# A change to a kernel

A Trainium2 kernel in Tile. Each change is traced through the code before it is run; then its result is given, and at the end why.

## The inputs

From the reference program:

~~~python
D_MODEL = 1024
BATCH = 1
SEQ = 512
DEPTH = 2
N_MIXERS = 2
NORM_EPS = 1e-6
D_RNN = 128 * round(4 * D_MODEL / (3 * 128))
LRU_BLOCKS = 16
LRU_BLOCK = D_RNN // LRU_BLOCKS
LRU_C = 8.0
CONV_WIDTH = 4
FOX_HEADS = 16
FOX_HEAD_DIM = D_MODEL // FOX_HEADS
QUERY_BLOCK = 128
PEER_HEADS = 8
PEER_KEYS = 128
PEER_EXPERTS = PEER_KEYS * PEER_KEYS
PEER_TOPK = 16
PEER_QDIM = 256
PEER_HALF = PEER_QDIM // 2
TOKEN_CHUNK = 128
kernel_name = 'hybrid_rglru_fox_peer_adaln'
~~~

The reference program's inputs, by name, type and shape:

~~~text
x: float32 [1, 512, 1024]
c: float32 [1, 1024]
l0_mix_norm_g: float32 [1024]
l0_mix_mod_w: float32 [1024, 3072]
l0_mix_mod_b: float32 [3072]
l0_lru_in_w: float32 [1024, 2816]
l0_lru_conv_w: float32 [4, 1408]
l0_lru_conv_b: float32 [1408]
l0_lru_ra_w: float32 [16, 88, 88]
l0_lru_ra_b: float32 [1408]
l0_lru_ri_w: float32 [16, 88, 88]
l0_lru_ri_b: float32 [1408]
l0_lru_lambda: float32 [1408]
l0_lru_out_w: float32 [1408, 1024]
l0_ffn_norm_g: float32 [1024]
l0_ffn_mod_w: float32 [1024, 3072]
l0_ffn_mod_b: float32 [3072]
l0_peer_q_w: float32 [1024, 2048]
l0_peer_subkey1: float32 [8, 128, 128]
l0_peer_subkey2: float32 [8, 128, 128]
l0_peer_u: float32 [16384, 1024]
l0_peer_v: float32 [16384, 1024]
l1_mix_norm_g: float32 [1024]
l1_mix_mod_w: float32 [1024, 3072]
l1_mix_mod_b: float32 [3072]
l1_fox_in_w: float32 [1024, 4112]
l1_fox_f_b: float32 [16]
l1_fox_q_norm_g: float32 [64]
l1_fox_k_norm_g: float32 [64]
l1_fox_out_w: float32 [1024, 1024]
l1_ffn_norm_g: float32 [1024]
l1_ffn_mod_w: float32 [1024, 3072]
l1_ffn_mod_b: float32 [3072]
l1_peer_q_w: float32 [1024, 2048]
l1_peer_subkey1: float32 [8, 128, 128]
l1_peer_subkey2: float32 [8, 128, 128]
l1_peer_u: float32 [16384, 1024]
l1_peer_v: float32 [16384, 1024]
~~~

## The kernel

This version passes the check below. Parts that the changes do not touch are left out, as marked.

~~~python
import itertools
import concourse.bass as bass
import concourse.tile as tile
from concourse import mybir
F32 = mybir.dt.float32
F32R = mybir.dt.float32r
BF = mybir.dt.bfloat16
F16 = mybir.dt.float16
I32 = mybir.dt.int32
U32 = mybir.dt.uint32
AF = mybir.ActivationFunctionType
OP = mybir.AluOpType
AX = mybir.AxisListType
PSUM = bass.MemoryType.PSUM
S = 512
# ... lines 16 to 31 left out
NEG = -3.0e38
# ... lines 33 to 61 left out
def setup(tc, ctx, g, x, c, out):
# ... lines 63 to 70 left out
    g.work = ctx.enter_context(pool(tc, name="work", bufs=2))
# ... lines 72 to 78 left out
    ji = offsets(g, g.work)
# ... lines 80 to 88 left out
def offsets(g, pool):
    ji = pool.tile([128, 128], I32, name="ji", tag="ji", bufs=1)
    g.nc.gpsimd.iota(ji, pattern=[[1, 128]], base=0, channel_multiplier=-1)
    return ji
# ... lines 93 to 98 left out
def x_loads(g, queue):
    g.xguard = pool(g.tc, name="xp", bufs=1, side="right")
    xp = g.xguard.__enter__()
    g.X = []
    g.xnext = g.outs.pop(0)
    for t in range(TC):
        xt = xp.tile([128, D], F32, name=f"x{t}")
        queue.dma_start(xt, g.xdram[t * 128:(t + 1) * 128, :])
        g.X.append(xt)
        yield
def store_x(g, t, half=None):
    ds = slice(0, D) if half is None else slice(half * 512, half * 512 + 512)
    g.tc.keep_in_program_order(g.nc.scalar.dma_start(g.xnext[t * 128:(t + 1) * 128, ds], g.X[t][:, ds]))
# ... lines 112 to 133 left out
        raw, bufs = self.g.wraw, 2
# ... lines 135 to 172 left out
def mod_gen(g, pool, mwT, sub, rows, bufs=2, pin=True, queue=None, ring=None, unit=1.2):
# ... lines 174 to 181 left out
    for k, r in enumerate(rows):
        wf = got.pop(0)
        dot = g.small.tile([128, 1], F32, name="mdot", tag="mdot")
        i = nc.vector.scalar_tensor_tensor(wf, wf, 1.0, g.sc, op0=OP.mult, op1=OP.mult, accum_out=dot)
        if pin:
            g.tc.keep_in_program_order(i)
        if KD <= r < 2 * KD:
            nc.vector.tensor_scalar(dot, dot, sub.b[:, r:r + 1], 1.0, op0=OP.add, op1=OP.add)
# ... lines 190 to 195 left out
def mod_pool(g, pool, mwT, sub, rows, bufs):
    nc = g.nc
    V, A, P = nc.vector, nc.scalar, nc.gpsimd
    pin = g.tc.keep_in_program_order
    if any(KD <= r < 2 * KD for r in rows):
        bg = pool.tile([128, KD], F32, name="mbg", tag="mbg", bufs=1)
        V.scalar_tensor_tensor(bg, sub.b[:, KD:2 * KD], 1.0, sub.g, op0=OP.add, op1=OP.mult)
    def summed(r, wf):
        dot = pool.tile([128, 1], F32, name="qdot", tag="qdot", bufs=4)
        pin(A.activation(wf, wf, AF.Copy, accum_out=dot))
        if KD <= r < 2 * KD:
            A.activation(sub.cols[r], dot, AF.Identity, scale=sub.g[:, r - KD:r - KD + 1], bias=bg[:, r - KD:r - KD + 1])
        else:
            A.activation(sub.cols[r], dot, AF.Identity, bias=sub.b[:, r:r + 1])
# ... lines 210 to 249 left out
def norm_first(g, mwT, sub):
    tc, nc = g.tc, g.nc
    V, A, T = nc.vector, nc.scalar, nc.tensor
# ... lines 253 to 257 left out
    with pool(tc, name="mw0", bufs=10) as mw, pool(tc, name="nw", bufs=2) as nw, \
# ... lines 259 to 282 left out
        V.scalar_tensor_tensor(bg, sub.b[:, KD:2 * KD], 1.0, sub.g, op0=OP.add, op1=OP.mult)
# ... lines 284 to 289 left out
        def dot(r):
            wf = rows.pop(r).rearrange("p a b -> p (a b)")
            d = nw.tile([128, 1], F32, name="dot", tag="dot", bufs=4)
            pin(V.scalar_tensor_tensor(wf, wf, 1.0, g.sc, op0=OP.mult, op1=OP.mult, accum_out=d))
            def column():
                if r < KD:
                    pin(A.activation(cols[r], d, AF.Identity, bias=sub.b[:, r:r + 1]))
                else:
                    k = r - KD
                    pin(A.activation(cols[r], d, AF.Identity, scale=sub.g[:, k:k + 1], bias=bg[:, k:k + 1]))
# ... lines 300 to 323 left out
        def finish(k):
            hk = nw.tile([128, S], F32, name="hk", tag="hk")
            pin(A.activation(hk, xt[k], AF.Identity, scale=cols[KD + k], bias=cols[k]))
# ... lines 327 to 350 left out
def normed_rows(g, nw, t, bufs=3):
    nc = g.nc
    V, A = nc.vector, nc.scalar
    X = g.X[t]
# ... lines 355 to 357 left out
    for i in range(2):
        A.activation(xn[:, half[i]], X[:, half[i]], AF.Square, scale=D ** -0.5, accum_out=ss[:, i:i + 1])
    ms = nw.tile([128, 1], F32, name="ms", tag="ms")
    V.tensor_scalar(ms, ss[:, 0:1], ss[:, 1:2], EPS, op0=OP.add, op1=OP.add)
    rs = nw.tile([128, 1], F32, name="rs", tag="rs")
    g.tc.keep_in_program_order(nc.gpsimd.tensor_tensor(rs, ms, g.mhalf, op=OP.pow))
    for i in range(2):
        V.tensor_scalar(xn[:, half[i]], X[:, half[i]], rs, None, op0=OP.mult)
    return xn
def squares(g, t, i):
# ... lines 368 to 372 left out
    g.tc.keep_in_program_order(g.nc.scalar.activation(xn[:, half], g.X[t][:, half], AF.Square, scale=D ** -0.5,
                                                      accum_out=ss[:, i:i + 1]))
def root(g, t):
    _, ss, ms, rs = g.rown[t]
    pin = g.tc.keep_in_program_order
    pin(g.nc.vector.tensor_scalar(ms, ss[:, 0:1], ss[:, 1:2], EPS, op0=OP.add, op1=OP.add))
    pin(g.nc.gpsimd.tensor_tensor(rs, ms, g.mhalf, op=OP.pow))
def scaled(g, t):
    xn, rs = g.rown[t][0], g.rown[t][3]
    for i in range(2):
        half = slice(i * D // 2, (i + 1) * D // 2)
        g.tc.keep_in_program_order(g.nc.vector.tensor_scalar(xn[:, half], g.X[t][:, half], rs, None, op0=OP.mult))
def norm(g, cols, ffn):
    tc, nc = g.tc, g.nc
    V, A, T = nc.vector, nc.scalar, nc.tensor
# ... lines 388 to 390 left out
    with pool(tc, name="hw", bufs=2) as nw, pool(tc, name="nps1", bufs=1, space=PSUM) as psum:
        if ffn:
            tc.keep_in_program_order(A.activation(g.spare[:, 0:1], g.mhalf, AF.Gelu))
        def finish(k, src, cs, act):
            n = cs.stop - cs.start
            hk = nw.tile([128, n], F32, name="hk", tag=f"hk{n}")
            A.activation(hk.rearrange("p (t c) -> p t c", c=128), src, AF.Identity, scale=cols[KD + k], bias=cols[k])
# ... lines 398 to 463 left out
def add_gated(g, t, cs, ps, grow):
    nc = g.nc
    n = cs.stop - cs.start
    tmp = g.work.tile([128, 512], F32, name="gt", tag="gt")
    pin = g.tc.keep_in_program_order
    pin(nc.vector.tensor_mul(tmp[:, :n], ps, grow[:, cs]))
    return lambda: pin(nc.vector.tensor_add(g.X[t][:, cs], g.X[t][:, cs], tmp[:, :n]))
# ... lines 471 to 526 left out
    def tile(self, *a, **k):
        self.n += 1
        return self.pools[(self.n - 1) % len(self.pools)].tile(*a, **k)
# ... lines 530 to 554 left out
def lru(g, h, head, conv, bias, lam, during, grow_fn, after):
    tc, nc = g.tc, g.nc
    V, A = nc.vector, nc.scalar
    with pool(tc, name="lruy", bufs=1) as ly:
# ... lines 559 to 561 left out
        with pool(tc, name="lru", bufs=1) as lp, pool(tc, name="lruw", bufs=2) as lw:
# ... lines 563 to 565 left out
            nc.sync.dma_start(gb, bias)
# ... lines 567 to 575 left out
            A.activation(th, az, AF.Tanh, scale=0.5)
            V.tensor_scalar(den, th, 3.0, None, op0=OP.add)
            V.reciprocal(den, den)
            V.tensor_scalar(u, th, -1.0, 1.0, op0=OP.mult, op1=OP.add)
# ... lines 580 to 589 left out
            with pool(tc, name="lps2", bufs=2, space=PSUM) as psum2:
# ... lines 591 to 594 left out
                def gates(chunks):
                    sg, T, m = {}, {}, {}
                    for o in chunks:
                        gh, gl = g.stream.take()
                        ins = [i for i in (o - 1, o, o + 1) if 0 <= i < NR]
                        for w in range(2):
# ... lines 601 to 607 left out
                            A.activation(sg[o, w], ps, AF.Tanh, scale=0.5, bias=gb[:, w, o:o + 1])
                    for o in chunks:
                        r = sg[o, 0]
                        T[o] = lw.tile([128, S], F32, name="T", tag="T")
                        A.activation(T[o], r, AF.Tanh, scale=sp2[:, o:o + 1], bias=sp2[:, o:o + 1])
                        A.activation(r, r, AF.Exp, scale=sp4[:, o:o + 1], bias=sp4[:, o:o + 1])
                    for o in chunks:
                        m[o] = lw.tile([128, S], F32, name="m", tag="m")
                        tc.keep_in_program_order(A.activation(m[o], T[o], AF.Sqrt, scale=0.25))
                    for o in chunks:
                        a, i_ = sg[o, 0], sg[o, 1]
                        V.scalar_tensor_tensor(m[o], a, 1.0, m[o], op0=OP.add, op1=OP.mult)
                        V.scalar_tensor_tensor(i_, i_, 1.0, xc[o], op0=OP.add, op1=OP.mult)
                        V.tensor_mul(m[o], m[o], i_)
                        hs = T[o]
                        V.tensor_tensor_scan(hs, a, m[o], 0.0, op0=OP.mult, op1=OP.add)
                        V.tensor_mul(hs, hs, ge[o])
                        split(g, yhi[:, o, :], ylo[:, o, :], hs)
                for j in range(NR):
# ... lines 627 to 631 left out
                    A.activation(xc[j], ps, AF.Identity, scale=cv[:, j, 3:4], bias=cv[:, j, 4:5])
                    for k in (2, 1, 0):
                        V.scalar_tensor_tensor(xc[j], xp[:, k:k + S], cv[:, j, k:k + 1], xc[j],
                                               op0=OP.mult, op1=OP.add)
# ... lines 636 to 661 left out
def atanh2(g, out, u, u2):
    V = g.nc.vector
    V.tensor_mul(u2, u, u)
    n = 8
    V.tensor_scalar(out, u2, 2.0 / (2 * n + 1), 2.0 / (2 * n - 1), op0=OP.mult, op1=OP.add)
    for k in range(n - 2, -1, -1):
        V.tensor_mul(out, out, u2)
        V.tensor_scalar(out, out, 2.0 / (2 * k + 1), None, op0=OP.add)
# ... lines 670 to 697 left out
def peer(g, norm_fn, u, v, grow_fn, query_rows, nq, last_rows, nd, cost):
    tc, nc = g.tc, g.nc
    V, A, T = nc.vector, nc.scalar, nc.tensor
# ... lines 701 to 706 left out
    with pool(tc, name="pk", bufs=1) as pk:
# ... lines 708 to 757 left out
        def search(hd):
# ... lines 759 to 762 left out
            for i in range(8):
                n = ROWN[i]
                V.tensor_tensor(cand[:, :, ROWO[i]:ROWO[i] + n], v2[:, :, 0:n],
                                v1[:, :, i:i + 1].to_broadcast([128, TC, n]), op=OP.add)
            V.tensor_tensor(cand[:, :, ROWO[8]:NCAND], v1[:, :, 8:16],
                            v2[:, :, 0:1].to_broadcast([128, TC, 8]), op=OP.add)
# ... lines 769 to 828 left out
        def fold(x, n, last):
            while n > 2:
                V.tensor_tensor(x[:, 0:n // 2, :], x[:, 0:n:2, :], x[:, 1:n:2, :], op=OP.add)
                n //= 2
            a, b = (x[:, i, :].rearrange("p (h k) -> p h k", h=PH) for i in range(2))
            V.tensor_tensor(last, a, b, op=OP.add)
# ... lines 835 to 875 left out
        def weights():
            ex = env["exp"] = rs.tile([128, TC, PH, TOPK], F32, name="exps")
            V.tensor_tensor(ex, top, top[:, :, :, 0:1].to_broadcast([128, TC, PH, TOPK]), op=OP.subtract)
            A.activation(ex, ex, AF.Exp)
            gs = env["sum"] = rs.tile([128, TC, PH], F32, name="sums")
            V.tensor_reduce(gs, ex, axis=AX.X, op=OP.add)
            V.reciprocal(gs, gs)
        def route(t):
# ... lines 884 to 891 left out
            if t >= nd - 1:
                ei = (pk if t >= nd else rt).tile([128, 128], I32, name="ei", tag="ei" if t >= nd else "back")
                V.scalar_tensor_tensor(ei, e[0], float(PK), e[1], op0=OP.mult, op1=OP.add)
                e.append(ei)
            yield RS * 1.1
        def looked_up(t, pu, pw, psum):
# ... lines 898 to 907 left out
            def fetch(j):
# ... lines 909 to 919 left out
                nc.gpsimd.indirect_dma_start(out=r, out_offset=None, in_=u,
                                             in_offset=bass.IndirectOffsetOnAxis(ap=eix[:, j:j + 1], axis=0))
# ... lines 922 to 930 left out
            for j in range(XT):
# ... lines 932 to 937 left out
                pin(V.scalar_tensor_tensor(r, r, 1.0, hn, op0=OP.mult, op1=OP.mult, accum_out=act[:, j:j + 1]))
# ... lines 939 to 950 left out
            V.tensor_reduce(most[own], back[own], axis=AX.X, op=OP.max, apply_absolute_value=True)
# ... lines 952 to 976 left out
        def dense_gates(t, pu, pw, psum, todo):
# ... lines 978 to 998 left out
            def products(n, p2, pg):
                st = pw.tile([128, 128, 16], F32, name="st", tag="st", bufs=3)
                for q in range(4):
# ... lines 1002 to 1010 left out
                    A.activation(st[:, :, q * 4:q * 4 + 4], gps.rearrange("p t e -> p e t"), AF.Copy, scale=1.0 / GSCALE)
# ... lines 1012 to 1037 left out
        def gathered(t, out):
# ... lines 1039 to 1041 left out
            def fetch(src, j):
                rows = env["gat"].tile([128, D], F32, name="rows", tag="gat")
                i = nc.gpsimd.indirect_dma_start(out=rows, out_offset=None, in_=src,
                                                 in_offset=bass.IndirectOffsetOnAxis(ap=ei[:, j:j + 1], axis=0))
# ... lines 1046 to 1053 left out
            for j in range(128):
                r = ahead.pop(0)
                tc.keep_in_program_order(
                    V.scalar_tensor_tensor(r, r, 1.0, hn, op0=OP.mult, op1=OP.mult, accum_out=act[:, j:j + 1]))
# ... lines 1058 to 1062 left out
            for j in range(128):
# ... lines 1064 to 1069 left out
                else:
                    i = V.scalar_tensor_tensor(acc, r, w, acc, op0=OP.mult, op1=OP.add)
# ... lines 1072 to 1114 left out
        with pool(tc, name="vw", bufs=2) as vw, pool(tc, name="vps", bufs=2, space=PSUM) as psum:
# ... lines 1116 to 1192 left out
            for t in range(TC - 1, -1, -1):
# ... lines 1194 to 1199 left out
                for d in range(2):
# ... lines 1201 to 1204 left out
                    add = add_gated(g, t, ds, acc[t][d] if t < nd else rest[t - nd][0][:, ds], env["grow"])
                    if t:
                        add()
                        if g.outs:
                            squares(g, t, d)
                    else:
                        late.append(add)
                for d, add in enumerate(late):
                    add()
                    if not g.outs:
                        store_x(g, t, d)
                if not g.outs:
                    if t:
                        store_x(g, t)
                elif t:
                    if t < TC - 1:
                        scaled(g, t + 1)
                    root(g, t)
                    if t == 1:
                        g.stream.more(1)
            g.order = range(TC - 1, -1, -1)
def log_sigmoid(g, lp, z, n):
    V, A = g.nc.vector, g.nc.scalar
    a, b, c, d = (lp.tile([n, S], F32, name=f"ls{i}", tag=f"ls{i}") for i in range(4))
    A.activation(a, z, AF.Abs)
    A.activation(a, a, AF.Tanh, scale=0.5)
    V.tensor_scalar(b, a, 3.0, None, op0=OP.add)
    V.reciprocal(b, b)
    V.tensor_scalar(a, a, -1.0, 1.0, op0=OP.mult, op1=OP.add)
    V.tensor_mul(a, a, b)
    atanh2(g, c, a, b)
    V.tensor_scalar(d, z, 0.0, None, op0=OP.min)
    V.tensor_sub(d, d, c)
    return d
def fox_plan(wqk, wv, wf, wog, out_w):
    blk = (KD, 128)
    vp = out_plan(wv, KD)
    plan = vp[:KD // 4] + [(wf, blk, 1)] + vp[KD // 4:] + [(wog[j], blk, 1) for j in range(LATE)]
    plan += [(wqk[j], blk, 2) for j in range(KD)] + [(wog[j], blk, 1) for j in range(LATE, KD)]
    return plan + out_plan(out_w, KD)
def fox(g, norm_fn, fb, qg, kg, during, grow_fn, after):
    tc, nc = g.tc, g.nc
    V, A, T = nc.vector, nc.scalar, nc.tensor
    cx = g.dram.tile([FH, 2, 4, S], F32R, name="cx")
    with pool(tc, name="foxy", bufs=1) as fy:
        y = fy.tile([128, KD, S], F32, name="y")
        eguard = pool(tc, name="eps", bufs=2, space=PSUM)
        eps = eguard.__enter__()
        order = list(g.order)
        with pool(tc, name="fox", bufs=1) as fp:
            steps = norm_fn()
            hhi, hlo = h = next(steps)
            vt = fp.tile([128, TC, D], F32, name="vt")
            def values(half, own, psum, ws, between=None):
                acc = {t: psum.tile([128, 512], F32, name="vacc", tag="vacc", bufs=2) for t in own}
                for i in range(KD // 2):
                    if len(ws) == i:
                        ws.append(g.stream.take(0))
                    whi, wlo = ws[i]
                    if between and i == 2:
                        between()
                    for k in (2 * i, 2 * i + 1):
                        for t in own:
                            ts = slice(t * 128, (t + 1) * 128)
                            T.matmul(acc[t], hhi[:, k, ts], whi[:, k % 2, :], start=(k == 0), stop=False)
                            T.matmul(acc[t], hhi[:, k, ts], wlo[:, k % 2, :], start=False, stop=False)
                            T.matmul(acc[t], hlo[:, k, ts], whi[:, k % 2, :], start=False, stop=(k == KD - 1))
                for t in own:
                    A.activation(vt[:, t, half * 512:half * 512 + 512], acc[t], AF.Copy, scale=0.5)
            ws = []
            values(0, order[:2], eps, ws, lambda: next(steps))
            for _ in steps:
                pass
            qgc = fp.tile([128, 1], F32, name="qgc")
            nc.sync.dma_start(qgc, qg)
            kgc = fp.tile([128, 1], F32, name="kgc")
            nc.sync.dma_start(kgc, kg)
            V.tensor_scalar(qgc, qgc, FE ** -0.5, None, op0=OP.mult)
            fbc = fp.tile([FH, 1], F32, name="fbc")
            nc.sync.dma_start(fbc, fb)
            sel = fp.tile([128, 128 + NU * 4 - 2], F32, name="sel")
            V.memset(sel, 0.0)
            for hd in range(2):
                r = NU * 4 - 2 + hd
                V.memset(sel[hd * 64:hd * 64 + 64, r:r + 1], 1.0)
            def chosen(i, u):
# ... lines 1291 to 1298 stand in the diff
                ps = psum.tile([128, S], F32, name="pacc", tag="acc")
                wf, = g.stream.take()
                for k in range(KD):
                    for x in h:
                        T.matmul(ps, wf[:, k, :], x[:, k, :], start=(k == 0 and x is hhi), stop=(k == KD - 1 and x is hlo))
                z = ff.tile([FH, S], F32, name="z")
                A.activation(z, ps[32:32 + FH], AF.Copy)
                V.scalar_tensor_tensor(z, ps[:FH], fbc, z, op0=OP.add, op1=OP.add)
                lf = log_sigmoid(g, ff, z, FH)
                one = ff.tile([FH, S], F32, name="one")
                V.tensor_tensor(one, z, z, op=OP.is_equal)
                cum = ff.tile([FH, S], F32, name="cum")
                V.tensor_tensor_scan(cum, one, lf, 0.0, op0=OP.mult, op1=OP.add)
                oner = ff.tile([FH, S], F32R, name="oner")
                V.tensor_copy(oner, one)
                ch = ff.tile([FH, S], F32R, name="ch")
                cl = ff.tile([FH, S], F32R, name="cl")
                split(g, ch, cl, cum)
                nch = ff.tile([FH, S], F32R, name="nch")
                ncl = ff.tile([FH, S], F32R, name="ncl")
                V.tensor_scalar(nch, ch, -1.0, None, op0=OP.mult)
                V.tensor_scalar(ncl, cl, -1.0, None, op0=OP.mult)
                for side, rows in enumerate(((oner, oner, ch, cl), (nch, ncl, oner, oner))):
                    for i, r in enumerate(rows):
                        tc.keep_in_program_order(nc.gpsimd.dma_start(cx[:, side, i, :], r))
                for i in range(2):
                    for u in range(NU):
                        ps = psum.tile([128, 128], F32, name="selps", tag="selps", bufs=2)
                        T.transpose(ps, chosen(i, u), g.ident)
                        A.activation(selT[:, i, u, :], ps, AF.Copy)
                ws = []
                values(1, order[:2], eps, ws)
                values(1, order[2:], psum, ws)
            eguard.__exit__(None, None, None)
            with pool(tc, name="foxw", bufs=2) as fw, \
                    pool(tc, name="fps", bufs=2, space=PSUM) as psum:
                def heads_norm(parts):
                    n = S // NU
                    ss = psum.tile([128, n], F32, name="ssq", tag="n", bufs=1)
                    raw = []
                    for i, gc in enumerate(parts):
                        ps = proj_t(g, psum, h)
                        sq = fw.tile([128, S], F32, name="sq", tag="sq", bufs=1)
                        A.activation(sq, ps, AF.Square)
                        r = fw.tile([128, S], F32, name="raw", tag=f"raw{i}")
                        A.activation(r, ps, AF.Copy, scale=gc)
                        for u in range(NU):
                            T.matmul(ss, chosen(i, u), sq[:, u * n:(u + 1) * n], start=(i == 0 and u == 0),
                                     stop=(i == 1 and u == NU - 1))
                        raw.append(r)
                    V.tensor_scalar(ss, ss, 1.0 / FE, EPS, op0=OP.mult, op1=OP.add)
                    V.reciprocal(ss, ss)
                    A.activation(ss, ss, AF.Sqrt)
                    rh = fw.tile([128, n], F32R, name="rh", tag="rh", bufs=1)
                    rl = fw.tile([128, n], F32R, name="rl", tag="rl", bufs=1)
                    split(g, rh, rl, ss)
                    out = []
                    for i, r in enumerate(raw):
                        b = psum.tile([128, S], F32, name="rsb", tag="n", bufs=1)
                        for u in range(NU):
                            us = slice(u * n, (u + 1) * n)
                            T.matmul(b[:, us], selT[:, i, u, :], rh, start=True, stop=False)
                            T.matmul(b[:, us], selT[:, i, u, :], rl, start=False, stop=True)
                        V.tensor_mul(r, r, b)
                        out.append(r)
                    return out
                def gate(j):
                    if j < LATE:
                        A.activation(y[:, j, :], proj_t(g, psum, h), AF.Tanh, scale=0.5)
                    else:
                        sg = fw.tile([128, S], F32, name="sg", tag="sq", bufs=1)
                        A.activation(sg, proj_t(g, psum, h), AF.Tanh, scale=0.5)
                        V.scalar_tensor_tensor(y[:, j, :], sg, 1.0, y[:, j, :], op0=OP.add, op1=OP.mult)
                bg = Background(*during(fw))
                for j in range(LATE):
                    gate(j)
                    bg.pump(1.2)
                def prepare(j):
                    qn, kn = heads_norm((qgc, kgc))
                    stacks = []
                    for par in range(2):
                        own = slice(par * 64, par * 64 + 64)
                        oth = slice(64 - par * 64, 128 - par * 64)
                        hd = j * 2 + par
                        qs = fw.tile([128, S], F32R, name="qs", tag="qs", bufs=4)
                        qx = fw.tile([68, S], F32R, name="qx", tag="qx", bufs=4)
                        A.activation(qs[own], qn[own], AF.Copy)
                        V.tensor_sub(qs[oth], qn[own], qs[own])
                        A.activation(qx[0:64], qn[own], AF.Copy)
                        nc.gpsimd.dma_start(qx[64:68], cx[hd, 0])
                        stacks.append([qs, qx])
                    for par in range(2):
                        own = slice(par * 64, par * 64 + 64)
                        oth = slice(64 - par * 64, 128 - par * 64)
                        hd = j * 2 + par
                        ks = fw.tile([128, S], F32R, name="ks", tag="ks", bufs=4)
                        kx = fw.tile([68, S], F32R, name="kx", tag="kx", bufs=4)
                        A.activation(ks[own], kn[own], AF.Copy)
                        A.activation(ks[oth], kn[own], AF.Copy)
                        V.tensor_sub(kx[0:64], kn[own], ks[own])
                        nc.gpsimd.dma_start(kx[64:68], cx[hd, 1])
                        stacks[par] += [ks, kx]
                    return stacks
                def attend(j, stacks):
                    vh = fw.tile([128, TC, 128], F32R, name="vh", tag="vh")
                    vl = fw.tile([128, TC, 128], F32R, name="vl", tag="vl")
                    split(g, vh, vl, vt[:, :, j * 128:(j + 1) * 128])
                    for par in range(2):
                        own = slice(par * 64, par * 64 + 64)
                        qs, qx, ks, kx = stacks[par]
                        pth = fw.tile([128, TC, S], F32R, name="pth", tag="pth", bufs=1)
                        ptl = fw.tile([128, TC, S], F32R, name="ptl", tag="ptl", bufs=1)
                        for qb in range(TC):
                            n = (qb + 1) * 128
                            qsl = slice(qb * 128, n)
# ... lines 1414 to 1425 stand in the diff
                            for kb in range(qb + 1):
                                T.transpose(tp[:, kb, :], p[:, kb * 128:kb * 128 + 128], g.ident)
                            split(g, pth[:, :qb + 1, qsl], ptl[:, :qb + 1, qsl], tp[:, :qb + 1, :])
                        o = psum.tile([128, S], F32, name="o", tag="o", bufs=1)
                        for kb in range(TC):
                            qsl = slice(kb * 128, S)
                            T.matmul(o[:, qsl], vh[:, kb, :], pth[:, kb, qsl], start=(kb == 0), stop=False)
                            T.matmul(o[:, qsl], vh[:, kb, :], ptl[:, kb, qsl], start=False, stop=False)
                            T.matmul(o[:, qsl], vl[:, kb, :], pth[:, kb, qsl], start=False, stop=(kb == TC - 1))
                        if j < LATE:
                            V.scalar_tensor_tensor(y[own, j, :], y[own, j, :], 1.0, o[own], op0=OP.add, op1=OP.mult)
                        else:
                            A.activation(y[own, j, :], o[own], AF.Copy)
                        bg.pump(1.2)
                ready = [prepare(0)]
                bg.pump(1.2)
                ready.append(prepare(1))
                for j in range(KD):
                    attend(j, ready[j])
                    if j + 2 < KD:
                        ready.append(prepare(j + 2))
                        bg.pump(1.2)
                    else:
                        bg.finish()
                        if j == KD - 1:
                            grow = grow_fn(psum)
                        n = (KD - LATE) // 2
                        for i in range(LATE + (j + 2 - KD) * n, LATE + (j + 3 - KD) * n):
                            gate(i)
        finish_mixer(g, y, KD, grow, after)
def model(tc, *aps):
    from contextlib import ExitStack
    a = dict(zip(NAMES, aps))
    g = Ctx()
    subs = ("l0_mix", "l0_ffn", "l1_mix", "l1_ffn")
    with ExitStack() as ctx:
        setup(tc, ctx, g, a["x"], a["c"], a["out"])
        mods = {p: Ctx() for p in subs}
        for p, m in mods.items():
            m.g = g.const.tile([128, KD], F32, name="gain_" + p)
            m.b = g.const.tile([128, 3 * KD], F32, name="bias_" + p)
            m.gate = g.const.tile([128, KD], F32, name="gate_" + p)
            m.cols = [g.const.tile([128, 1], F32, name=f"col_{p}{r}") for r in range(2 * KD)]
            m.cols += [m.gate[:, r:r + 1] for r in range(KD)]
        def vectors(*ps):
            for p in ps:
                tc.nc.sync.dma_start(mods[p].b, a[p + "_mb"])
                tc.nc.sync.dma_start(mods[p].g, a[p + "_g"])
        vectors(subs[0])
        first = [r + o for r in range(8) for o in (0, 8)]
        gate = range(16, 24)
        every = (*first, *gate)
        def mod(p, pool, rows=(*first, *gate), bufs=2, queue=tc.nc.gpsimd, ring=None):
            return mod_gen(g, pool, a[p + "_mw"], mods[p], rows, bufs, bufs < 8, queue, ring, 1.45 if ring else 1.2)
        def queried(p, pool, rows):
            return mod_pool(g, pool, a[p + "_mw"], mods[p], list(rows), QROWS)
        def grow(p):
            return lambda psum: row_of(g, psum, mods[p].gate, "grow")
        def normed(p):
            return lambda: norm(g, mods[p].cols, p.endswith("ffn"))
        def arg(p, *names):
            return [a[p + n] for n in names]
        g.stream = Stream(g, lru_plan(*arg("lru_", "in", "gates", "out"))
                          + peer_plan(*arg("l0_", "qw", "sk", "uT", "vp"))
                          + fox_plan(*arg("fox_", "qk", "v", "f", "og", "out"))
                          + peer_plan(*arg("l1_", "qw", "sk", "uT", "vp")))
        def flat(n):
            return a[n].rearrange("c e a b -> (c e) (a b)")
        g.stream.folded = a["fox_f"]
        h, head = norm_first(g, a["l0_mix_mw"], mods["l0_mix"])
        vectors(*subs[1:])
        lru(g, h, head, *arg("lru_", "conv", "bias", "lam"),
            lambda p: (mod("l0_mix", p, gate, MB), mod("l0_ffn", p, first, MB), mod("l1_mix", p, every[:AT], MB)),
            grow("l0_mix"), lambda p: ())
        peer(g, normed("l0_ffn"), flat("l0_u"), flat("l0_v"), grow("l0_ffn"),
             lambda p: (queried("l0_ffn", p, gate), queried("l1_mix", p, every[AT:])), 30 / 15, None, 3, PUMP)
        fox(g, normed("l1_mix"), *arg("fox_", "fb", "qg", "kg"), lambda p: (mod("l1_ffn", p, first[M1:], 1),),
            grow("l1_mix"), lambda p: (later(2.4), mod("l1_ffn", p, first[:M1], 4)))
        peer(g, normed("l1_ffn"), flat("l1_u"), flat("l1_v"), grow("l1_ffn"),
             lambda p: (queried("l1_ffn", p, gate),), 9 / 15, None, 3, PUMP)
        drop_x(g)
def layouts(inp):
# ... lines 1508 to 1524 left out
    def pairs(a, b):
        return C(np.stack([a, b], axis=2))
# ... lines 1527 to 1556 left out
    for l in ("l0", "l1"):
        w = blocks(f[l + "_peer_q_w"])
        o[l + "_qw"] = pairs(w[0::2], w[1::2])
        sk = np.stack([f[l + "_peer_subkey1"], f[l + "_peer_subkey2"]], axis=1)
# ... lines 1561 to 1566 left out
NAMES = ["x", "c",
         *(p + s for p in ("l0_mix", "l0_ffn", "l1_mix", "l1_ffn") for s in ("_mw", "_mb", "_g")),
         *("lru_" + n for n in ("in", "conv", "bias", "gates", "lam", "out")),
# ... lines 1570 to 1584 left out
~~~

## The check

Each version is built for the chip and then run in the instruction-level simulator with its race detector on. The run must end, and the outputs must be finite and agree with the reference within bounds. A version can fail by a data race, a semaphore race, a deadlock, NaN or inf, wrong values, a read of memory that it has not written, or a refusal by the build. The simulator fills memory that was never written with NaN and refuses most reads of bytes that still belong to an earlier tile. Tile gives a tile its slot at its first write; tiles of one tag take their slots in the order in which the code first writes them, while other ready work may be reordered; a deadlock over slots is found when the kernel is built.

## Change 1, to the kernel above

~~~diff
--- before.py
+++ after.py
@@ -1291,8 +1291,9 @@
                 r = NU * 4 - 2 - u * 4 - i * 2
                 return sel[:, r:r + 128]
             selT = fp.tile([128, 2, NU, 128], F32R, name="selT")
-            mask = fp.tile([128, 128], F32, name="mask")
-            V.tensor_scalar(mask, offsets(g, g.work), 0.5, -1.0e30, op0=OP.is_gt, op1=OP.mult)
+            mask = fp.tile([128, S], F32, name="mask")
+            V.memset(mask[:, :S - 128], 0.0)
+            V.tensor_scalar(mask[:, S - 128:], offsets(g, g.work), 0.5, -1.0e30, op0=OP.is_gt, op1=OP.mult)
             with pool(tc, name="foxf", bufs=1) as ff, \
                     pool(tc, name="fps0", bufs=1, space=PSUM) as psum:
                 values(0, order[2:], psum, ws)
@@ -1414,12 +1415,11 @@
                             s = psum.tile([128, S], F32, name="s", tag="s")
                             T.matmul(s[:, :n], qs[:, qsl], ks[:, :n], start=True, stop=False)
                             T.matmul(s[:, :n], qx[:, qsl], kx[:, :n], start=False, stop=True)
-                            V.tensor_add(s[:, qsl], s[:, qsl], mask)
                             nm = fw.tile([128, 1], F32, name="nm", tag="nm")
-                            V.tensor_reduce(nm, s[:, :n], axis=AX.X, op=OP.max, negate=True)
-                            p = fw.tile([128, S], F32, name="p", tag="p")
+                            V.tensor_tensor_reduce(out=s[:, :n], in0=s[:, :n], in1=mask[:, S - n:], scale=-1.0, scalar=3e38, op0=OP.add, op1=OP.min, accum_out=nm)
+                            p = fw.tile([128, S], F32, name="p", tag="p", bufs=1)
                             l = fw.tile([128, 1], F32, name="l", tag="l")
-                            A.activation(p[:, :n], s[:, :n], AF.Exp, bias=nm, accum_out=l)
+                            A.activation(p[:, :n], s[:, :n], AF.Exp, bias=nm, scale=-1.0, accum_out=l)
                             V.reciprocal(l, l)
                             V.tensor_scalar(p[:, :n], p[:, :n], l, None, op0=OP.mult)
                             tp = psum.tile([128, TC, 128], F32, name="tp", tag="tp")
~~~

### Trace

1. Hunk 1: `mask` in pool `fp` grows from [128,128] to [128,512] F32 (512 to 2048 bytes per partition). A memset writes columns 0:384 and the `is_gt` line writes 384:512.
Hunk 2, in `attend`: the in-place mask add and the negated max reduce are removed. One `V.tensor_tensor_reduce` now reads PSUM `s[:, :n]` and SBUF `mask[:, S - n:]`, and writes `s[:, :n]` and `nm`. Tag "p" of `fw` goes from two buffers to one. The Exp gains `scale=-1.0`.

2. Does the mask slice line up with the keys? `n = (qb + 1) * 128`.
qb=0: n=128, slice 384:512, triangle only.
qb=1: n=256, slice 256:512, 128 zeros then the triangle.
qb=3: n=512, slice 0:512, 384 zeros then the triangle.
The removed add touched `s[:, qsl]`, columns qb*128 to n, which are always the last 128 of the n. The triangle lands there each time, and both operands are n wide.

3. Is each mask byte written before it is read? `V.memset(mask[:, :S - 128], 0.0)` covers 0:384 and `mask[:, S - 128:]` covers 384:512, with no gap and no overlap. The iota gives column minus partition, so a key later than its query gets -1e30 and the diagonal gets 0. That meaning is unchanged. Tile records the dependency on both writers, and `fp` stays open through `attend`.

4. Do the signs agree? With `op0=OP.add`, `scale=-1.0` on the sum and `op1=OP.min` started from 3e38, out is -(s+m) and nm is min(-(s+m)) = -max(s+m). The old reduce with `negate=True` gave that same nm. The Exp then computes exp(-1*out + nm) = exp(s+m-max). At the largest element the argument is 0, so the sum `l` is at least 1. At masked elements out is about 1e30 and the argument about -1e30, which gives 0. The value 3e38 is below the fp32 limit and above 1e30, so it never wins the minimum, and the diagonal always leaves an unmasked key. The builder's definition of the fused operation is not printed; its argument names fit this reading, and the code around it is consistent only with it.

5. Are the operands legal? The Trainium skill's PSUM page allows a VectorE instruction one tensor input from PSUM. Here `s` is that input and `mask` is in SBUF. The output is F32, the four-byte width PSUM requires, and `nm` is a [128,1] F32 in SBUF. Only one tensor input is in SBUF, so the two-SBUF-input quadrant hang does not apply. Could in-place output overwrite unread input? Output and input are the same elements at the same addresses, and a PSUM operand excludes the two-port mode that splits a pattern in halves. In place is sound.

6. Are the reads of `s` and `nm` ordered? The two matmuls write all n columns, with `start=True` then `stop=True`; then VectorE reads and rewrites them, then ScalarE reads `s[:, :n]` with bias `nm`. These are tile accesses on different engines, and Tile places the waits for both outputs and keeps same-bank accesses apart. The removed add and reduce carried no hand-written wait.

7. Can one buffer of "p" deadlock? For qb=0, p is written by Exp, scaled by VectorE and read by one transpose. For qb=1, Exp waits for that transpose to release the slot. The transpose needs a `tp` slot (two buffers), freed by `split`, whose destinations `pth` and `ptl` wait only for the previous `par`'s output matmuls. At qb=3 four transposes read p, then the next `par`'s qb=0 Exp waits for them. Every release depends on earlier work only: none of qb's transposes needs a later p. The background work pumped after each `par` reads no p. The chain loses overlap but has no cycle.

8. Does space hold? `fp` grows 1536 bytes and `fw` falls by one 2048-byte p slot, so the attention phase shrinks by 512 bytes. The `foxf` phase has only the growth: four `ls` tiles and eight others of 2048 bytes make 24576 bytes. `fw`, not yet open then, holds 32768 bytes in qs, qx, ks and kx alone, plus 16384 in pth and ptl. The earlier phase is therefore not the peak. PSUM tags are untouched.

9. No fault stands. The riskiest new access is the fused in-place reduce over PSUM with the mask slice; `in1=mask[:, S - n:]` closes its alignment and `scale=-1.0` in the Exp closes its sign. What remains open is the builder's acceptance of add/min with an accumulator output. The forecast is a pass.

Verdict before the run: it passes the check (chance of passing: 83 in 100).

### Result

The version passed the check.

## Why change 1 passed

A near version produced NaN or inf:

~~~text
NonfiniteError: dt.float32@s_15640_set:[[512, 128], [1, 128]]_acted has 8139 nonfinite elements, 49.676513671875%
~~~

From that version to this one:

~~~diff
--- before.py
+++ after.py
@@ -1292,6 +1292,7 @@
                 return sel[:, r:r + 128]
             selT = fp.tile([128, 2, NU, 128], F32R, name="selT")
-            mask = fp.tile([128, 128], F32, name="mask")
-            V.tensor_scalar(mask, offsets(g, g.work), 0.5, -1.0e30, op0=OP.is_gt, op1=OP.mult)
+            mask = fp.tile([128, S], F32, name="mask")
+            V.memset(mask[:, :S - 128], 0.0)
+            V.tensor_scalar(mask[:, S - 128:], offsets(g, g.work), 0.5, -1.0e30, op0=OP.is_gt, op1=OP.mult)
             with pool(tc, name="foxf", bufs=1) as ff, \
                     pool(tc, name="fps0", bufs=1, space=PSUM) as psum:
@@ -1416,8 +1417,8 @@
                             T.matmul(s[:, :n], qx[:, qsl], kx[:, :n], start=False, stop=True)
                             nm = fw.tile([128, 1], F32, name="nm", tag="nm")
-                            V.tensor_tensor_reduce(out=s[:, qsl], in0=s[:, qsl], in1=mask, scale=-1.0, scalar=3e38, op0=OP.add, op1=OP.min, accum_out=nm)
-                            p = fw.tile([128, S], F32, name="p", tag="p")
+                            V.tensor_tensor_reduce(out=s[:, :n], in0=s[:, :n], in1=mask[:, S - n:], scale=-1.0, scalar=3e38, op0=OP.add, op1=OP.min, accum_out=nm)
+                            p = fw.tile([128, S], F32, name="p", tag="p", bufs=1)
                             l = fw.tile([128, 1], F32, name="l", tag="l")
-                            A.activation(p[:, :n], s[:, :n], AF.Exp, bias=nm, accum_out=l)
+                            A.activation(p[:, :n], s[:, :n], AF.Exp, bias=nm, scale=-1.0, accum_out=l)
                             V.reciprocal(l, l)
                             V.tensor_scalar(p[:, :n], p[:, :n], l, None, op0=OP.mult)
~~~

The riskiest point is the sign. `V.tensor_tensor_reduce` with `scale=-1.0` leaves -(s+mask) in `s` and its minimum, -max(s+mask), in `nm`. `scale=-1.0` in the Exp turns the tile back, so the argument is (s+mask)-max: at most 0, and about -1e30 where masked.

The near version has the same negated write but calls `AF.Exp` with `bias=nm` and no scale. Masked scores then enter as about +1e30, and Exp overflows. Its message names a [128,128] view of `s` with row step 512, so the first query block, qb=0, n=128. A strict upper triangle there has 128·127/2 = 8128 elements; the message counts 8139 of 16384. The other 11 are likely unmasked scores so negative that the flipped argument, -s-max, overflows the Exp; no run shows which.

At qb=0 `qsl` and `:n` are the same columns, so the narrower slice did not cause this message. For later blocks the passing `s[:, :n]` and `mask[:, S - n:]` matter as well: with `qsl` alone the earlier keys would be neither negated nor counted in the minimum (not run). The deciding rule, that the scale reaches the written output, comes from the code and the message together.

The trace in hindsight. Step 4 decided it. Its reading of the fused operation was a guess from argument names, and it said so; the near version's message confirms that reading, since an output without the negation would have sent the masked scores to 0 instead of overflow. The pass settles step 9's doubt about the builder accepting add with min and `accum_out`, and the one-buffer "p" of step 7. The recounted sums hold: 1536 added, 2048 freed, 12 tiles of 2048 bytes making 24576. Steps 5 and 6 rest on the skill's PSUM page and on Tile's ordering; the pass alone proves nothing about a chip.

To carry over. When a fused reduce negates the tile it writes back as well as its accumulator, check that the Exp reading that tile undoes the sign and that the slice written spans every column the Exp reads. A mask of -1e30 turns a missed sign into infinity.
